# A change to a kernel

A Trainium2 kernel in raw Bass for eight cores. Each change is traced through the code before it is run; then its result is given, and at the end why.

## The inputs

From the reference program:

~~~python
D_MODEL = 1024
BATCH = 1
SEQ = 1024
DEPTH = 1
CHUNK = 64
EPS = 1e-6
SSM_HEADS = 16
SSM_HEAD_DIM = 64
SSM_WIDTH = SSM_HEADS * SSM_HEAD_DIM
SSM_GROUPS = 2
D_STATE = 128
SSM_CONV = 4
XBC_WIDTH = SSM_WIDTH + 2 * SSM_GROUPS * D_STATE
ATTN_HEADS = 16
KV_HEADS = 4
HEAD_DIM = 64
ATTN_WIDTH = ATTN_HEADS * HEAD_DIM
KV_WIDTH = KV_HEADS * HEAD_DIM
WINDOW = 128
WINDOW_CHUNKS = WINDOW // CHUNK
ROPE_DIMS = HEAD_DIM // 4
ROPE_THETA = 500000.0
MIX_WIDTH = SSM_WIDTH + ATTN_WIDTH
IN_WIDTH = SSM_WIDTH + XBC_WIDTH + SSM_HEADS + ATTN_WIDTH + 2 * KV_WIDTH
D_FF = 2816
FFN_CONV = 3
kernel_name = 'hymba_ssd_swa_sink_convglu_block'
_drawn_inputs = setup_inputs
def setup_inputs(seed: int = 0) -> dict:
    key = jax.random.key(seed)
    ks = jax.random.split(key, 20)
    f32 = jnp.float32
    x = jax.random.normal(ks[0], (BATCH, SEQ, D_MODEL), f32)
    offset = jax.random.randint(ks[1], (BATCH, 1), 0, 1024) * CHUNK
    positions = (offset + jnp.arange(SEQ)[None, :]).astype(jnp.int32)
    norm_mix = 1.0 + 0.02 * jax.random.normal(ks[2], (DEPTH, D_MODEL), f32)
    w_in = jax.random.normal(ks[3], (DEPTH, D_MODEL, IN_WIDTH), f32) * D_MODEL ** -0.5
    conv_w = jax.random.normal(ks[4], (DEPTH, SSM_CONV, XBC_WIDTH), f32) * SSM_CONV ** -0.5
    conv_b = 0.02 * jax.random.normal(ks[5], (DEPTH, XBC_WIDTH), f32)
    dt0 = jnp.exp(jax.random.uniform(ks[6], (DEPTH, SSM_HEADS), f32, np.log(1e-3), np.log(1e-1)))
    dt_bias = dt0 + jnp.log(-jnp.expm1(-dt0))
    a_log = jnp.log(jax.random.uniform(ks[7], (DEPTH, SSM_HEADS), f32, 1.0, 16.0))
    d_skip = 1.0 + 0.1 * jax.random.normal(ks[8], (DEPTH, SSM_HEADS), f32)
    ssm_norm = 1.0 + 0.02 * jax.random.normal(ks[9], (DEPTH, SSM_WIDTH), f32)
    q_norm = 1.0 + 0.02 * jax.random.normal(ks[10], (DEPTH, HEAD_DIM), f32)
    k_norm = 1.0 + 0.02 * jax.random.normal(ks[11], (DEPTH, HEAD_DIM), f32)
    sinks = 0.5 * jax.random.normal(ks[12], (DEPTH, ATTN_HEADS), f32)
    w_out = jax.random.normal(ks[13], (DEPTH, MIX_WIDTH, D_MODEL), f32) * MIX_WIDTH ** -0.5
    norm_ffn = 1.0 + 0.02 * jax.random.normal(ks[14], (DEPTH, D_MODEL), f32)
    w_ffn_in = jax.random.normal(ks[15], (DEPTH, D_MODEL, 2 * D_FF), f32) * D_MODEL ** -0.5
    ffn_conv_w = jax.random.normal(ks[16], (DEPTH, FFN_CONV, D_FF), f32) * FFN_CONV ** -0.5
    ffn_conv_b = 0.02 * jax.random.normal(ks[17], (DEPTH, D_FF), f32)
    w_ffn_out = jax.random.normal(ks[18], (DEPTH, D_FF, D_MODEL), f32) * D_FF ** -0.5
    return {'x': x, 'positions': positions, 'norm_mix': norm_mix, 'w_in': w_in,
            'conv_w': conv_w, 'conv_b': conv_b, 'dt_bias': dt_bias, 'a_log': a_log,
            'd_skip': d_skip, 'ssm_norm': ssm_norm, 'q_norm': q_norm, 'k_norm': k_norm,
            'sinks': sinks, 'w_out': w_out, 'norm_ffn': norm_ffn, 'w_ffn_in': w_ffn_in,
            'ffn_conv_w': ffn_conv_w, 'ffn_conv_b': ffn_conv_b, 'w_ffn_out': w_ffn_out}
def setup_inputs(seed=0):
    import zlib
    import numpy as np
    out = dict(_drawn_inputs(seed))
    spreads = {}
    factors = {'norm_mix': 2.829,
     'conv_b': 2.997,
     'ssm_norm': 4.523,
     'q_norm': 8.0,
     'k_norm': 8.0,
     'sinks': 8.0,
     'norm_ffn': 4.507,
     'ffn_conv_b': 6.382,
     'd_skip': 40.526}
    for name, (base, spread) in spreads.items():
        noise = np.random.default_rng([zlib.crc32(name.encode()), seed]).standard_normal(out[name].shape)
        drawn = base * np.exp(spread * noise) if base else spread * noise
        out[name] = __import__('jax').numpy.asarray(drawn.astype(out[name].dtype))
    for name, factor in factors.items():
        out[name] = (out[name] * factor).astype(out[name].dtype)
    return out
~~~

## The kernel

This version passes the check below. Parts that the changes do not touch are left out, as marked.

~~~python
import itertools
from contextlib import ExitStack
import numpy as np
import concourse.bass as bass
from concourse import mybir
F32 = mybir.dt.float32
F32R = mybir.dt.float32r
I32 = mybir.dt.int32
ACT = mybir.ActivationFunctionType
ALU = mybir.AluOpType
AX = mybir.AxisListType
NCORES = 8
P = 128
L = 1024
# ... lines 15 to 19 left out
SSM_H, SSM_P, SSM_G, STATE, SSM_CONV = 16, 64, 2, 128, 4
SSM_W = SSM_H * SSM_P
Q_H, KV_H, HD, CHUNK = 16, 4, 64, 64
GRP = Q_H // KV_H
ROPE = HD // 4
# ... lines 25 to 29 left out
KV0 = Q0 + Q_H * HD
D_FF = 2816
NF = D_FF // P
FFN_CONV = 3
BIG = 1e30
OWN = L // NCORES
HALO = FFN_CONV - 1
NE = OWN + HALO
E0 = L - NE
KEY0 = L - 2 * P
NKEY = L - KEY0
QPAD = 8
NQ, QC0 = OWN + QPAD, L - OWN - QPAD
CC0 = E0 - 4
NC_ = L - CC0
NCH = 256
NCHUNK = L // NCH
PRE_T = KEY0 // P
NBX = 2 * SSM_G + NK
EARLY_SLOTS = 8
SLOTS = 18
LOW_ROW = 32
SPREAD = LOW_ROW + SSM_H
GROUP = 4
NG = -(-NF // GROUP)
WIDTH = [min(GROUP, NF - g * GROUP) * P for g in range(NG)]
VALUES = [(g, i) for g in range(NG) for i in range(WIDTH[g] // P)]
# ... lines 57 to 62 stand in the diff
        FFN_ORDER.append(("gate", _f))
    if _f == DOWN_LAG + 1:
        FFN_ORDER.append(("down", 0))
    if _f + GROUP < NF:
        FFN_ORDER.append(("value", _f + GROUP))
    if _f > DOWN_LAG:
# ... lines 69 to 75 stand in the diff
UNITS = WINDOWS + BLOCKS + LATE_WINDOWS + [("attn", m) for m in range(NK)] + [("ssm", m) for m in range(NK)] + FFN_ORDER
UNIT = {name: n for n, name in enumerate(UNITS)}
NU = len(UNITS)
U_OUT = UNIT["attn", 0]
SPLIT = [UNIT[name] for name in BLOCKS] + [UNIT[name] for name in FFN_ORDER if name[0] != "gate"]
SPLIT_NO = {UNITS[u]: n for n, u in enumerate(SPLIT)}
NBUF = 3
def buf(n):
    return n % 2 if n < NB else (n - NB) % NBUF
NB = len(BLOCKS)
VEC, _n = {}, 0
for _name, _w in (("g_mix", NK), ("g_ffn", NK), ("g_ssm", NK), ("conv_w", NBX * SSM_CONV), ("conv_b", NBX), ("ffn_w", NF * FFN_CONV),
                  ("ffn_b", NF), ("gq", 1), ("gq_pair", 1), ("gk", 1), ("gk_pair", 1), ("dskip", NK), ("valid", NT), ("inv_freq", 1),
                  ("sink", 8), ("sink_halo", 1), ("dt_bias", SSM_H), ("a_log", SSM_H), ("key_mask", CHUNK)):
    VEC[_name] = slice(_n, _n + _w)
    _n += _w
NVEC = _n
CST, _n = {}, 0
for _name, _w in (("ident", P), ("ones", P), ("upto", P), ("after", P), ("half", 2), ("cap6", NE), ("cap7", NE), ("fold", SSM_H)):
    CST[_name] = slice(_n, _n + _w)
    _n += _w
NCST = _n
# ... lines 98 to 106 left out
    def link(self, ins, meanwhile=lambda: None):
# ... lines 108 to 111 left out
def over(ap, n):
    return ap.unsqueeze(1).to_broadcast([ap.shape[0], n, ap.shape[1]])
def each(ap, n):
    return ap.unsqueeze(2).to_broadcast([ap.shape[0], ap.shape[1], n])
def share(nc, ctx, *groups):
    size = lambda group: sum(-(-int(np.prod(shape[1:])) // 8) * 8 for _, shape, _ in group)
# ... lines 118 to 127 left out
def build():
# ... lines 129 to 133 left out
    pos_d = dram_in("pos", [P, NKEY], I32)
# ... lines 135 to 140 left out
    sb = lambda name, shape, dt=F32: ctx.enter_context(nc.sbuf_tensor(name, shape, dt))
    sem = lambda name: ctx.enter_context(nc.semaphore(name))
# ... lines 143 to 149 left out
    own = share(nc, ctx, [("qT", [P, 8 * NQ], F32), ("kT", [P, 2, NKEY], F32), ("vt", [P, 3, KV_H * HD], F32)],
                [("rs_e0", [P, NE], F32), ("rs_e1", [P, NE], F32), ("x_ext_sb", [P, NK, NE], F32)])
    qT, kT, vt, xn = (own[n] for n in ("qT", "kT", "vt", "x_ext_sb"))
# ... lines 153 to 169 left out
    ones_r, key_mask = sb("ones_r", [P, P], F32R), sb("key_mask", [P, CHUNK], F32R)
    scan_size = 2 * NT * P + 2 * 4 * NE + 2 * 2 * NE
    late = share(nc, ctx, [("x_sb", [P, NCHUNK, NK, NCH], F32)],
                 [("qraw", [P, 8 * NQ], F32), ("turns", [P, 2, NKEY], F32), ("ksq", [P, 2, NKEY], F32),
                  ("k_wide", [P, 8, HD], F32), ("cconv", [P, 2, NE], F32), ("rest_of_scan", [P, scan_size // 4], F32),
                  ("rest", [P, 2, NKEY], F32), ("kswap", [P, 2, NKEY], F32), ("qsq", [P, 8 * NQ], F32),
                  ("qswap", [P, 8 * NQ], F32)],
# ... lines 177 to 179 left out
    x_sb, aT, probT, turns, ksq, k_wide, cconv, rest, qraw, kswap, qsq, qswap = (
        late[n] for n in ("x_sb", "aT", "probT", "turns", "ksq", "k_wide", "cconv", "rest", "qraw", "kswap", "qsq", "qswap"))
    xall, W, Ce, prob = ([late[f"{n}{i}"] for i in range(2)] for n in ("xall", "W", "Ce", "prob"))
    three = share(nc, ctx,
# ... lines 184 to 189 left out
                  + [(f"vsb{n}", [P, GROUP * P], F32) for n in range(2)])
# ... lines 191 to 196 left out
    kraw, vraw = (before_b[:, n * 2 * NKEY:(n + 1) * 2 * NKEY].rearrange("p (m t) -> p m t", m=2) for n in range(2))
    posi, dtT = S[:, 0:NKEY].bitcast(I32), conv[1]
    wave, ang = (S[:, NKEY:3 * NKEY].rearrange("p (w t) -> p w t", w=2), S[:, 3 * NKEY:])
    spins = cb[:, :, :, :].rearrange("p g t n -> p (g t n)")[:, 0:2 * NKEY].rearrange("p (w t) -> p w t", w=2)
    craw = before_b[:, 4 * NKEY:4 * NKEY + 2 * NC_].rearrange("p (m t) -> p m t", m=2)
    x_sq = [sq.rearrange("p (k t) -> p k t", k=NK) for sq in (flat3(zy)[:, 0:NK * NCH], three["conv"][:, :, :].rearrange("p a b -> p (a b)"))]
    k_wave, q_wave = turns, rest[:, :, 0:NQ]
# ... lines 204 to 214 left out
    psum = lambda name, banks: ctx.enter_context(nc.psum_tensor(name, [P, banks, 512], F32))
    pa, pt, pu = psum("ps_proj", 4), psum("ps_turn", 2), psum("ps_attn", 2)
    ident, ones, upto, after, half, fold = (cst[:, CST[n]] for n in ("ident", "ones", "upto", "after", "half", "fold"))
# ... lines 218 to 223 left out
    chunk_cols = lambda i: slice(chunk(i) * NCH, (chunk(i) + 1) * NCH)
    h_chunk = lambda i, part, ks: hT[:, ks, part, chunk_cols(i)]
    h_full = x_sb[:, chunk(0)]
    k_half = [slice(0, NK // 2), slice(NK // 2, NK)]
# ... lines 228 to 231 left out
    marks = flat(pa[:, 2:, :]).rearrange("p (n c) -> p n c", c=P)
    heads_out = pa[:, 2, :]
    v_tiles = flat(pu[:, :, :]).rearrange("p (n c) -> p n c", c=P)
    k_sums_ps = pu[:, 1, NCH:NCH + 8]
    q_sums_ps = pu[:, 0, 8 * QPAD:8 * QPAD + 17]
    pair_bank = lambda p: pa[:, p % 4 if p < NPAIR else (p - NPAIR) % 2, :]
    decay_ps = pu[:, 1, 0:2 * NE]
    stat_cols = [slice(16, 17), slice(0, 8), slice(8, 16)]
    sink_of = [vec[:, VEC["sink_halo"]], vec[:, VEC["sink"]], vec[:, VEC["sink"]]]
    nsink_of = [nsink[:, 8:9], nsink[:, 0:8], nsink[:, 0:8]]
    part_q = [QPAD, CHUNK, CHUNK]
    part_at = [0, 8 * QPAD, 8 * QPAD + 8 * CHUNK]
    part_cols = lambda a: slice(part_at[a], part_at[a] + 8 * part_q[a])
    by_block = lambda ap, a: ap.rearrange("p (b q) -> p b q", q=part_q[a])
    part_wave = lambda a, w: over(q_wave[:, w, a and QPAD + (a - 1) * CHUNK:QPAD + a * CHUNK], 8)
    prob_of = [prob[1][:, 0:1, :], prob[0][:, :, :], prob[1][:, :, :]]
    marks_of = [marks[:, 0:1, :], marks, marks]
# ... lines 249 to 266 left out
    rest_sums, ones_set, later_done = sem("rest_sums"), sem("ones_set"), sem("later_done")
# ... lines 268 to 294 left out
    with ctx, nc.Block() as block:
        @block.sync
        def _(sp):
# ... lines 298 to 310 left out
            def swap_halves(dst, src, landed):
                for head in (0, HD):
                    for to, at in ((head, head + RH), (head + RH, head)):
                        sp.dma_start(dst[to:to + RH], src[at:at + RH]).then_inc(landed, 16)
# ... lines 315 to 328 left out
            for u in range(EARLY_SLOTS, NU):
# ... lines 330 to 333 left out
                if u == UNIT["z", 0]:
# ... lines 335 to 338 left out
                    swap_halves(qswap, qraw, q_swapped)
                unit(u)
            for n in range(2):
                cols = slice(n * 512, (n + 1) * 512)
# ... lines 343 to 346 left out
        def _(act):
            def split_hi(n):
                wait_raw(act, SPLIT[n])
                if PRIOR[n] is not None:
                    act.wait_ge(split_used, PRIOR[n] + 1)
                nc.scalar.activation(w_hi[buf(n)][:, :], raw[slot(SPLIT[n])][:, :], ACT.Copy).then_inc(w_hi_done, 1)
            def square_x(i):
                if i >= 2:
                    act.wait_ge(x_summed, i - 1)
                for h in range(2):
                    act.wait_ge(x_in[i + 1 if i else h], 16)
                    src = x_sb[:, chunk(i), k_half[h]] if i else first_half(h)
                    nc.scalar.activation(x_sq[i % 2][:, k_half[h]], src, ACT.Square).then_inc(x_squared, 1)
# ... lines 360 to 375 left out
            def gained(dst, src, gain, k, sem_):
                nc.scalar.activation(dst[:, k, :], src[:, k, :], ACT.Copy, scale=one(gain, k)).then_inc(sem_, 1)
# ... lines 378 to 380 left out
            def exps(a):
                cs = stat_cols[a]
                act.wait_ge(ntop_done, a + 1)
                for n in range(cs.stop - cs.start):
                    c = slice(cs.start + n, cs.start + n + 1)
                    nc.scalar.activation(prob_of[a][:, n, :], marks_of[a][:, n, :], ACT.Exp, bias=ntop[:, c], scale=q_rs[:, c], accum_out=row_sum[:, c])
                nc.scalar.activation(sink_exp[:, cs], sink_arg[:, cs], ACT.Exp).then_inc(exp_done, 1)
            def copy_probT(a):
                act.wait_ge(prob_turned, a + 1)
                n = 1 if a == 0 else 8
                nc.scalar.activation(probT[:, 0:n, :], marks[:, 0:n, :], ACT.Copy).then_inc(probT_done, 1)
# ... lines 392 to 418 left out
            def conv_gate(f):
# ... lines 420 to 422 left out
                nc.scalar.activation(cv[f % 2][:, :], gate_sb[f % 2][:, HALO:], ACT.Identity, bias=one("ffn_b", f),
# ... lines 424 to 427 left out
            def hidden_high(f):
                act.wait_ge(hidf_done, f + 1)
                if f >= DOWN_LAG:
                    act.wait_ge(split_used, SPLIT_NO["down", f - DOWN_LAG] + 1)
                nc.scalar.activation(hid[f % DOWN_LAG][:, 0], hidf[f % 2][:, :], ACT.Copy).then_inc(hid_hi, 1)
            def h2_high(m):
                nc.scalar.activation(h2s[:, m, 0, :], xn[:, m, HALO:], ACT.Copy, scale=one("g_ffn", m)).then_inc(h2_hi, 1)
            def copy_value(g):
                act.wait_ge(split_used, SPLIT_NO["value", max(v for v in range(NF) if VALUES[v][0] == g)] + 1)
                if g >= 2:
                    act.wait_ge(value_turned, g - 1)
                nc.scalar.activation(vsb[g % 2][:, 0:WIDTH[g]], pa[:, 2 + g % 2, 0:WIDTH[g]], ACT.Copy).then_inc(value_copied, 1)
# ... lines 440 to 457 left out
            split_hi(0)
            x_root(3)
            split_hi(1)
# ... lines 461 to 463 left out
            for b in range(2 + NK):
# ... lines 465 to 473 left out
                if b == 1:
                    act.wait_ge(v_turned, 1)
                    nc.scalar.activation(vt[:, :, :], flat(pu[:, :, :])[:, 0:3 * KV_H * HD].rearrange("p (r c) -> p r c", r=3), ACT.Copy).then_inc(v_done, 1)
                    act.wait_ge(c_conv, 1)
                    nc.scalar.activation(CT[:, :, :], cconv[:, :, :], ACT.Silu).then_inc(c_silu, 1)
                if b == 3:
                    wait_used(act, UNIT["q", 7])
                    nc.scalar.activation(qsq[:, :], qraw[:, :], ACT.Square).then_inc(q_sq, 1)
                if b in (5, 7, 9):
                    copy_probT((b - 5) // 2)
                if b == 2:
                    act.wait_ge(rest_sums, 1)
                    nc.scalar.activation(t4[:, 0:PRE_T, :], pa[:, 2, 0:PRE_T * SSM_H].rearrange("p (t h) -> p t h", h=SSM_H), ACT.Exp).then_inc(r_exp, 1)
# ... lines 487 to 489 left out
                if b + 2 < NB:
                    split_hi(b + 2)
# ... lines 492 to 503 left out
            nc.scalar.activation(zr, zr, ACT.Silu).then_inc(z_silu, 1)
            copy_state(7)
            for n, ks in enumerate((range(NK - 1), range(NK - 1, NK))):
                act.wait_ge(gated, n + 1)
                for k in ks:
                    gained(mixS, yv, "g_ssm", k, mixS_done)
                nc.scalar.activation(zr[:, ks.start:ks.stop, :], yv[:, ks.start:ks.stop, :], ACT.Square).then_inc(y_sq, 1)
            split_hi(NB)
            token_root(0)
            for m in range(NK):
                act.wait_ge(xn_done, m + 1)
                gained(h2, xn, "g_ffn", m, h2_done)
                nc.scalar.activation(zr[:, m, :], xn[:, m, :], ACT.Square).then_inc(xn_sq, 1)
                h2_high(m)
                if m in (1, 3):
                    split_hi(NB + (m + 1) // 2)
            token_root(1)
            copy_xnT(0)
            copy_xnT(1)
            split_hi(NB + 3)
            conv_gate(0)
            split_hi(NB + 4)
            copy_value(0)
# ... lines 527 to 535 stand in the diff
                if f == 2:
                    act.wait_ge(rs_turned, 1)
                    nc.scalar.activation(token_rs[:, :], rs_ps[:, 0:1], ACT.Copy).then_inc(token_rs_done, 1)
                silu_gate(f)
                if 3 <= f < TAIL:
                    split_hi(SPLIT_NO["down", f - 3])
                if f == TAIL:
                    split_hi(SPLIT_NO["down", AHEAD[f] + 1])
                if f == NF - 1:
                    split_hi(SPLIT_NO["down", f])
                hidden_high(f)
                if f == TAIL:
                    split_hi(SPLIT_NO["down", AHEAD[f] + 2])
                    copy_value(NG - 1)
        @block.gpsimd
        def _(pool):
            c = Chain(pool, pool_step)
            def inverse_root(dst, src, n):
                c.link(nc.gpsimd.tensor_tensor(dst, src, power[:, 0:n], ALU.pow))
            def add_squares(ks):
                for k in ks:
                    c.link(nc.gpsimd.tensor_tensor(zr[:, 0, :], zr[:, 0, :], zr[:, k, :], ALU.add))
            def spread_acs(j):
                if j >= 2:
                    pool.wait_ge(decay_mm, j - 1)
                nc.gpsimd.tensor_tensor(acsD[j % 2][0:SPREAD, :, :], over(acsT[0:SPREAD, :].bitcast(F32), 2), each(fold[0:SPREAD, 2 * j:2 * j + 2], NE), ALU.mult).then_inc(spread_done, 1)
            def scan_step(j):
                g = j // (NK // SSM_G)
                pool.wait_ge(c_exp, j + 1)
                nc.gpsimd.tensor_tensor(Ce[j % 2][:, :, :], Ce[j % 2][:, :, :], over(CT[:, g, :], 2), ALU.mult).then_inc(Ce_done, 1)
                if j + 2 < NK:
                    spread_acs(j + 2)
            def skip(j):
# ... lines 569 to 571 left out
                nc.gpsimd.tensor_scalar(xd[j % 2][:, :], conv[j % 2][:, E0:], one("dskip", j), None, ALU.mult).then_inc(xd_done, 1)
# ... lines 573 to 576 left out
            for b in range(2 + NK):
# ... lines 578 to 583 left out
                if b == 0:
# ... lines 585 to 589 left out
                    for dst, at, gain in ((k_wave, 0, "gk"), (q_wave, NKEY - NQ, "gq")):
# ... lines 591 to 594 left out
                    nc.gpsimd.tensor_copy(k_wide[:, :, :], each(k_rs[:, :], HD)).then_inc(k_widened, 1)
# ... lines 596 to 617 left out
        def _(dve):
            c = Chain(dve, vector_step)
            def split_lo(n):
                dve.wait_ge(w_hi_done, n + 1)
                nc.vector.tensor_tensor(w_lo[buf(n)][:, :], raw[slot(SPLIT[n])][:, :], w_hi[buf(n)][:, :].bitcast(F32), ALU.subtract).then_inc(w_lo_done, 1)
# ... lines 623 to 628 left out
                sq = x_sq[i % 2]
                dve.wait_ge(x_squared, 2 * i + 2)
                c.link(nc.vector.tensor_tensor(sq[:, 0:4], sq[:, 0:4], sq[:, 4:], ALU.add))
                c.link(nc.vector.tensor_tensor(sq[:, 0:2], sq[:, 0:2], sq[:, 2:4], ALU.add))
                nc.vector.tensor_tensor(sq[:, 0], sq[:, 0], sq[:, 1], ALU.add).then_inc(x_halved, 1)
            def h_low(i):
                for h in range(2):
                    dve.wait_ge(h_hi, 2 * i + h + 1)
                    if i:
                        for k in range(4 * h, 4 * h + 4):
                            ins = nc.vector.scalar_tensor_tensor(h_chunk(i, 1, k), x_sb[:, chunk(i), k], one("g_mix", k), h_chunk(i, 0, k).bitcast(F32), ALU.mult, ALU.subtract)
                    else:
                        ins = nc.vector.tensor_tensor(h_chunk(i, 1, k_half[h]), x_sb[:, chunk(i), k_half[h]], h_chunk(i, 0, k_half[h]).bitcast(F32), ALU.subtract)
                    ins.then_inc(h_lo, 1)
            def invert_rms(i):
                dve.wait_ge(rms_done, i + 1)
                nc.vector.reciprocal(rs_x[:, chunk_cols(i)], rs_x[:, chunk_cols(i)]).then_inc(rs_done, 1)
            def take(p):
                kind, m = PAIRS[p]
                c0, cols = COLUMNS[kind]
                ps, norm = two(pair_bank(p)[:, 0:2 * cols], cols), rs_x[:, c0:c0 + cols]
                wait_used(dve, UNIT[kind, m + 1])
# ... lines 651 to 661 stand in the diff
                nc.vector.tensor_tensor(dst, src, norm, ALU.mult).then_inc(taken, 1)
            def wave_angles():
                dve.wait_ge(pos_in, 16)
                c.link(nc.vector.tensor_scalar(ang[:, :], posi[:, :], one("inv_freq"), None, ALU.mult))
                for w, quarter in enumerate((0.0, 0.25)):
                    ins = nc.vector.tensor_scalar(spins[:, w], ang[:, :], float(1 / (2 * np.pi)), quarter, ALU.mult, ALU.add)
                c.link(ins)
                nearest = 1.5 * 2.0 ** 23
                c.link(nc.vector.tensor_scalar(spins[:, :, :], spins[:, :, :], nearest, None, ALU.add))
                c.link(nc.vector.tensor_scalar(spins[:, :, :], spins[:, :, :], nearest, None, ALU.subtract))
                left, src = 2 * np.pi, over(ang[:, :], 2)
                for n in range(4):
                    m, e = np.frexp(left)
                    piece = float(np.ldexp(np.floor(m * 256) / 256, e)) if n < 3 else float(np.float32(left))
                    left -= piece
                    c.link(nc.vector.scalar_tensor_tensor(wave[:, :, :], spins[:, :, :], -piece, src, ALU.mult, ALU.add))
                    src = wave[:, :, :]
                c.link(nc.vector.tensor_scalar(wave[:, 1], wave[:, 1], float(np.pi / 2), None, ALU.add))
                nc.vector.tensor_scalar(wave[:, :, :], wave[:, :, :], 3.1415925, -3.1415925, ALU.min, ALU.max).then_inc(angles, 1)
            def cosines():
                dve.wait_ge(waves_made, 2)
                nc.vector.tensor_tensor(kT[:, :, :], kraw[:, :, :], over(k_wave[:, 1, :], 2), ALU.mult).then_inc(k_cos, 1)
                dve.wait_ge(taken, NPAIR)
                for a in range(3):
                    nc.vector.tensor_tensor(by_block(qT[:, part_cols(a)], a), by_block(qraw[:, part_cols(a)], a), part_wave(a, 1), ALU.mult).then_inc(q_cos, 1)
            def k_finish():
                dve.wait_ge(k_swapped, 64)
                dve.wait_ge(k_cos, 1)
                c.link(nc.vector.tensor_tensor(kswap[:, :, :], kswap[:, :, :], over(k_wave[:, 0, :], 2), ALU.mult))
                c.link(nc.vector.tensor_tensor(kT[:, :, :], kT[:, :, :], kswap[:, :, :], ALU.add))
                dve.wait_ge(k_rs_turned, 1)
                nc.vector.tensor_tensor(kT[:, :, :], kT[:, :, :], two(pu[:, 0, :], NKEY), ALU.mult).then_inc(k_done, 1)
            def q_finish(a):
                q, other = qT[:, part_cols(a)], qswap[:, part_cols(a)]
                dve.wait_ge(q_swapped, 64)
                dve.wait_ge(q_cos, a + 1)
                c.link(nc.vector.tensor_tensor(by_block(other, a), by_block(other, a), part_wave(a, 0), ALU.mult))
# ... lines 699 to 724 left out
            def heads(a):
                dve.wait_ge(pv_mm, a + 1)
                if a == 0:
                    src, dst = heads_out[:, 0:8 * QPAD].rearrange("p (b q) -> p b q", q=QPAD)[:, :, QPAD - HALO:], aT[:, :, 0:HALO]
                else:
                    src, dst = heads_out.rearrange("p (b q) -> p b q", q=CHUNK), aT[:, :, HALO + (a - 1) * CHUNK:HALO + a * CHUNK]
                nc.vector.tensor_copy(dst, src).then_inc(aT_done, 1)
            def decays_begin():
                dts = pt[:, 0, 0:NT * SSM_H].rearrange("p (t h) -> p t h", h=SSM_H)
                dve.wait_ge(dt_turned, 1)
                c.link(nc.vector.tensor_tensor(t1[:, :, :], dts, over(vec[:, VEC["dt_bias"]], NT), ALU.add))
# ... lines 736 to 739 left out
            def decays_end():
# ... lines 741 to 750 left out
                nc.vector.scalar_tensor_tensor(dA[:, :, :], dt[:, :, :], -1.0, over(ea[:, :], NT), ALU.mult, ALU.mult).then_inc(dA_ready, 1)
            def decay_sums():
# ... lines 753 to 755 left out
                nc.vector.tensor_scalar(nacs[:, :, :], pa[:, 2, at:at + 2 * SSM_H].rearrange("p (t h) -> p t h", h=SSM_H), -1.0, None, ALU.mult)
                at += 2 * SSM_H + 2 * P - NE
                acs = pa[0:SSM_H, 2, at:at + NE]
# ... lines 759 to 762 left out
            def take_half(b, n):
# ... lines 764 to 769 left out
                cols = slice(n * 512, (n + 1) * 512)
                nc.vector.tensor_tensor(pre[:, SSM_CONV - 1 + cols.start:SSM_CONV - 1 + cols.stop], pa[:, n, :], rs_x[:, cols], ALU.mult).then_inc(pre_done, 1)
# ... lines 772 to 784 left out
            def read_x(j):
# ... lines 786 to 791 left out
                weights = wx[:, :, 2 * j:2 * j + 2].unsqueeze(3).to_broadcast([P, NT, 2, SSM_P])
# ... lines 793 to 805 left out
            def mix_weights(j):
# ... lines 807 to 809 left out
                nc.vector.tensor_tensor(W[j % 2][:, :, :, :], W[j % 2][:, :, :, :], cb[:, g].unsqueeze(2).to_broadcast([P, 2, 2, NE]), ALU.mult).then_inc(W_done, 1)
# ... lines 811 to 818 left out
            def gate_y(ks):
                nc.vector.tensor_tensor(yv[:, ks.start:ks.stop, :], yv[:, ks.start:ks.stop, :], zr[:, ks.start:ks.stop, :], ALU.mult).then_inc(gated, 1)
            def attn_add(m):
# ... lines 822 to 825 left out
                nc.vector.tensor_tensor(xn[:, m, :], pa[:, m % 4, 0:NE], xe[:, m, :], ALU.add).then_inc(attn_added, 1)
            def ssm_add(m):
                wait_used(dve, UNIT["ssm", m])
                c.link(nc.vector.tensor_tensor(ssm_part[m % 2][:, :], pa[:, m % 4, 0:NE], rs_e[0][:, :], ALU.mult))
                nc.vector.tensor_tensor(xn[:, m, :], ssm_part[m % 2][:, :], xn[:, m, :], ALU.add).then_inc(xn_done, 1)
            def read_gate(f):
# ... lines 832 to 834 left out
                nc.vector.tensor_tensor(gate_sb[f % 2][:, :], pa[:, f % 2, 0:NE], rs_e[1][:, :], ALU.mult).then_inc(gate_read, 1)
# ... lines 836 to 843 left out
            def hidden(f):
                g, i = f // GROUP, f % GROUP
# ... lines 846 to 848 left out
            def h2_low(m):
                dve.wait_ge(h2_hi, m + 1)
                nc.vector.tensor_tensor(h2s[:, m, 1, :], h2[:, m, HALO:], h2s[:, m, 0, :].bitcast(F32), ALU.subtract).then_inc(h2_lo, 1)
            def hidden_low(f):
                dve.wait_ge(hid_hi, f + 1)
                nc.vector.tensor_tensor(hid[f % DOWN_LAG][:, 1], hidf[f % 2][:, :], hid[f % DOWN_LAG][:, 0].bitcast(F32), ALU.subtract).then_inc(hid_lo, 1)
            nc.vector.memset(eps[:, :], EPS).then_inc(eps_set, 1)
            c.link(nc.vector.memset(power_one[:, :], 1.0))
            nc.vector.tensor_copy(ones_r[:, :], power_one[:, :].to_broadcast([P, P])).then_inc(ones_set, 1)
            scale_x()
            halve_x(0)
            h_low(0)
            dve.wait_ge(vec_in, 16)
            wave_angles()
            halve_x(1)
            dve.wait_ge(wdt_in, 16)
            nc.vector.tensor_tensor(wdt_gained[:, :, :], wdt[:, :, :], each(vec[:, VEC["g_mix"]], 32), ALU.mult).then_inc(wdt_scaled, 1)
            h_low(1)
            invert_rms(0)
            take(0)
            halve_x(2)
            take(1)
# ... lines 871 to 876 stand in the diff
            halve_x(3)
            take(5)
            h_low(3)
            split_lo(0)
            take(6)
            invert_rms(2)
            split_lo(1)
            x_dead(dve)
            nc.vector.tensor_copy(key_mask[:, :], vec[:, VEC["key_mask"]])
            nc.vector.tensor_scalar(nsink[:, :], vec[:, VEC["sink"].start:VEC["sink_halo"].stop], -1.0, None, ALU.mult)
            nc.vector.memset(pre[:, 0:SSM_CONV - 1], 0.0)
            invert_rms(3)
            for p in range(7, NPAIR):
                take(p)
            dve.wait_ge(rs_done, NCHUNK)
            dve.wait_ge(dt_mm, NCHUNK)
            nc.vector.tensor_tensor(dtT, flat(pt[:, :, :]), rs_x[:, :], ALU.mult).then_inc(dt_copied, 1)
            for b in range(2 + NK):
                if b == 3:
                    decay_sums()
                take_half(b, 0)
                if b == 1:
# ... lines 899 to 904 left out
                if b == 0:
                    dve.wait_ge(k_ss, 1)
                    nc.vector.tensor_scalar(k_ms[:, :], k_sums_ps, 1.0 / HD, EPS, ALU.mult, ALU.add).then_inc(k_ms_done, 1)
# ... lines 908 to 911 left out
                if b == 3:
                    dve.wait_ge(q_ss, 1)
                    nc.vector.tensor_scalar(q_ms[:, :], q_sums_ps, HD * EPS, None, ALU.add).then_inc(q_ms_done, 1)
# ... lines 915 to 937 left out
                if b + 2 < NB:
                    split_lo(b + 2)
# ... lines 940 to 954 left out
            attn_add(2)
            y_add(7)
            dve.wait_ge(y_done, 8)
            gate_y(range(NK - 1, NK))
            for m in range(3, NK):
                attn_add(m)
            split_lo(NB)
            invert_token_rms(0)
            for m in range(NK):
                ssm_add(m)
                if m:
                    h2_low(m - 1)
                if m in (2, 4):
                    split_lo(NB + m // 2)
            h2_low(NK - 1)
            invert_token_rms(1)
            read_gate(0)
            split_lo(NB + 3)
            convolve_gate(0)
            split_lo(NB + 4)
            for f in range(NF):
                if f:
# ... lines 977 to 985 stand in the diff
                    split_lo(SPLIT_NO["down", f - 3])
                if f == TAIL:
                    split_lo(SPLIT_NO["down", AHEAD[f] + 1])
                    split_lo(SPLIT_NO["down", AHEAD[f] + 2])
                if f == NF - 1:
                    split_lo(SPLIT_NO["down", f])
            hidden_low(NF - 1)
            dve.wait_ge(token_rs_done, 1)
            dve.wait_ge(xnT_done, 2)
            for n, (made, done) in enumerate(((left_made, o_left), (split_used, o_right))):
                cols = slice(n * 512, (n + 1) * 512)
                dve.wait_ge(made, len(SPLIT) if n else 1)
                nc.vector.scalar_tensor_tensor(o[:, cols], pu[:, n, :], token_rs[:, :], xnT[:, cols], ALU.mult, ALU.add).then_inc(done, 1)
        @block.tensor
        def _(pe):
            mm, turn = nc.tensor.matmul, nc.tensor.transpose
            def project(u, ps, tokens, ready=None):
                s = slot(u)
                wait_raw(pe, u)
                for k in range(NK):
                    if ready is not None:
                        pe.wait_ge(ready, k + 1)
                    ins = mm(ps, raw[s][:, k * P:(k + 1) * P], tokens(k), start=k == 0, stop=k == NK - 1)
                ins.then_inc(used, 1)
            def windows(p):
                c0, n = COLUMNS[WINDOWS[2 * p][0]]
                if p >= 4:
                    pe.wait_ge(taken, p - 3)
                for u in (2 * p, 2 * p + 1):
                    project(u, pair_bank(p)[:, u % 2 * n:(u % 2 + 1) * n], lambda k: h_full[:, k, c0 - KEY0:c0 - KEY0 + n], None if u else x_scaled)
# ... lines 1016 to 1025 left out
            def sum_x(i):
# ... lines 1027 to 1029 left out
                if not i:
                    pe.wait_ge(ones_set, 1)
                mm(x_sums[i], ones_r[:, :].bitcast(F32), x_sq[i % 2][:, 0], start=True, stop=True).then_inc(x_summed, 1)
            def turn_v():
# ... lines 1034 to 1036 left out
                for r in range(3):
                    for m in range(2):
                        ins = turn(v_tiles[:, 2 * r + m, :], vraw[:, m, r * CHUNK:r * CHUNK + P], ident)
                ins.then_inc(v_turned, 1)
            def k_sums():
# ... lines 1042 to 1044 left out
                for t in range(2):
                    for m in range(2):
                        at = t * 4 + m * 2
                        ins = mm(k_sums_ps[:, at:at + 2], ksq[:, m, t * P:(t + 1) * P], half, start=True, stop=True)
                ins.then_inc(k_ss, 1)
            def turn_k_rs():
                pe.wait_ge(k_widened, 1)
                pe.wait_ge(v_done, 1)
                for t in range(2):
                    for m in range(2):
                        at = t * 4 + m * 2
                        ins = turn(pu[:, 0, m * NKEY + t * P:m * NKEY + (t + 1) * P], flat(k_wide[:, at:at + 2, :]), ident)
                ins.then_inc(k_rs_turned, 1)
            def q_sums():
                pe.wait_ge(q_sq, 1)
                pe.wait_ge(k_done, 1)
                for a in (1, 2):
                    for b in range(4):
                        at = stat_cols[a].start + b
                        mm(q_sums_ps[:, at:at + 5:4], qsq[:, part_at[a] + b * P:part_at[a] + (b + 1) * P], half, start=True, stop=True)
                for m in range(2):
                    for s in range(2):
                        j = 2 * m + s
                        ins = mm(q_sums_ps[32 * j:32 * j + 32, 16:17], qsq[:, 32 * m:32 * m + 32], half[:, s:s + 1], start=True, stop=True)
                ins.then_inc(q_ss, 1)
            def scores(a):
                if a == 0:
                    pe.wait_ge(q_done, 3)
# ... lines 1073 to 1090 stand in the diff
                pe.wait_ge(prob_done, a + 1)
                for n in range(1 if a == 0 else 8):
                    ins = turn(marks[:, n, :], prob_of[a][:, n, :], ident)
                ins.then_inc(prob_turned, 1)
            def values(a):
                pe.wait_ge(probT_done, a + 1)
                for m, i in itertools.product(range(2), range(2 if a else 1)):
                    for s in range(2):
                        rows, j = slice(s * HD, (s + 1) * HD), 2 * m + s
                        v, at = vt[:, a, j * HD:(j + 1) * HD], (4 * m + 2 * i) * CHUNK
                        if a == 0:
                            ins = mm(heads_out[rows, 32 * m:32 * m + 32], v, probT[:, 0, 32 * j:32 * j + 32], start=True, stop=True)
                        else:
                            ins = mm(heads_out[rows, at:at + P], v, probT[:, 4 * s + 2 * m + i, :], start=True, stop=True)
                ins.then_inc(pv_mm, 1)
            def dt_chunk(i):
                if i:
                    pe.wait_ge(wdt_scaled, 1)
                    pe.wait_ge(x_in[i + 1], 16)
                else:
                    pe.wait_ge(x_scaled, NK)
                    pe.wait_ge(wdt_in, 16)
                c = chunk(i)
                for k in range(NK):
                    rows = slice(k % 4 * 32, (k % 4 + 1) * 32)
                    ins = mm(pt[rows, c // 2, c % 2 * NCH:(c % 2 + 1) * NCH], (wdt_gained if i else wdt)[:, k, :], x_sb[:, c, k, :], start=k < 4, stop=k >= 4)
                ins.then_inc(dt_mm, 1)
            def turn_dt():
                pe.wait_ge(dt_copied, 1)
                for t in range(NT):
                    ins = mm(pt[:, 0, t * SSM_H:(t + 1) * SSM_H], dtT[:, t * P:(t + 1) * P], fold, start=True, stop=True)
                ins.then_inc(dt_turned, 1)
            def sum_decays(part):
                cols = lambda t0, t1: dA[:, t0:t1, :].rearrange("p t h -> p (t h)")
                ps, n = pa[:, 2, :], PRE_T * SSM_H
                if not part:
                    pe.wait_ge(dA_ready, 1)
                    pe.wait_ge(taken, NPAIR)
                    mm(ps[:, 0:n], after, cols(0, PRE_T), start=True, stop=False)
                    pe.wait_ge(later_done, 1)
                    mm(ps[:, 0:n - SSM_H], ones, later[:, :, :].rearrange("p t h -> p (t h)"), start=False, stop=True).then_inc(rest_sums, 1)
                    return
                pe.wait_ge(r_exp, 1)
                mm(ps[:, n:n + 2 * SSM_H], upto, cols(PRE_T, NT), start=True, stop=False)
                n += SSM_H
                mm(ps[:, n:n + SSM_H], ones, cols(PRE_T, PRE_T + 1), start=False, stop=True)
                n += SSM_H
                mm(ps[0:SSM_H, n:n + P], cols(PRE_T, PRE_T + 1), upto, start=True, stop=True)
                mm(ps[0:SSM_H, n + P:n + 2 * P], cols(PRE_T + 1, NT), upto, start=True, stop=False)
                mm(ps[0:SSM_H, n + P:n + 2 * P], cols(PRE_T, PRE_T + 1), ones, start=False, stop=True).then_inc(sums, 1)
            def block_half(b, n):
# ... lines 1142 to 1149 left out
                for wt, part_ in PASSES:
                    if wt == "lo" and n == 0:
                        pe.wait_ge(w_lo_done, b + 1)
                    for k in range(NK):
                        ins = mm(pa[:, n, :], weights[wt][:, k * P:(k + 1) * P], hT[:, k, part_, n * 512:(n + 1) * 512],
# ... lines 1155 to 1165 left out
            def b_times_c(g):
                pe.wait_ge(tile_read, g + 1)
                pe.wait_ge(c_silu, 1)
                for t in range(2):
                    ins = mm(pt[:, 0, t * NE:(t + 1) * NE], conv[g % 2][:, KEY0 + t * P:KEY0 + (t + 1) * P], CT[:, g, :], start=True, stop=True)
                ins.then_inc(cb_mm, 1)
            def state(j):
                g = j // (NK // SSM_G)
                pe.wait_ge(tile_read, j + 3)
                for t in range(PRE_T):
                    ins = mm(pt[:, 0, 0:STATE], bt[:, t, g, :], xall[j % 2][:, t, :], start=t == 0, stop=t == PRE_T - 1)
                ins.then_inc(st_mm, 1)
            def repeat_decays(j):
# ... lines 1179 to 1182 left out
                else:
                    pe.wait_ge(k_done, 1)
                    pe.wait_ge(ones_set, 1)
                mm(decay_ps, ones_r[:, :], flat(acsD[j % 2][:, :, :]), start=True, stop=True).then_inc(decay_mm, 1)
            def scan_out(j):
# ... lines 1188 to 1194 left out
                halves = [(pu[h * SSM_P:(h + 1) * SSM_P, 0, 0:NE], slice(h * SSM_P, (h + 1) * SSM_P), h) for h in range(2)]
                for t in range(2):
                    for ps, rows, h in halves:
                        mm(ps, xall[j % 2][:, PRE_T + t, rows], W[j % 2][:, t, h], start=t == 0, stop=False)
                for ps, rows, h in halves:
                    ins = mm(ps, S[:, j * P + h * SSM_P:j * P + (h + 1) * SSM_P], Ce[j % 2][:, h], start=False, stop=True)
                ins.then_inc(y_mm, 1)
            def sum_tokens(n):
                pe.wait_ge(e_added, n + 1)
                mm(e_sums, ones, zr[:, 0, :], start=True, stop=True).then_inc(e_summed, 1)
            def attn_out(m):
# ... lines 1206 to 1210 left out
                project(U_OUT + m, pa[:, m % 4, 0:NE], lambda k: aT[:, k, :])
            def ssm_out(m):
# ... lines 1213 to 1216 left out
                project(UNIT["ssm", m], pa[:, m % 4, 0:NE], lambda k: mixS[:, k, :], None if m else mixS_done)
            def turn_token_rs():
                pe.wait_ge(e_rs_done, 2)
                turn(rs_ps, rs_e[1][:, HALO:], ident).then_inc(rs_turned, 1)
            def turn_xn(m):
                pe.wait_ge(xn_done, m + 1)
                turn(pu[:, m // 4, (m % 4) * P:(m % 4 + 1) * P], xn[:, m, HALO:], ident).then_inc(xn_turned, 1)
            def gate(f):
# ... lines 1225 to 1228 left out
                project(UNIT["gate", f], pa[:, f % 2, 0:NE], lambda k: h2[:, k, :], None if f else h2_done)
            def value(v):
                g, i = VALUES[v]
                n, width = SPLIT_NO["value", v], WIDTH[g]
# ... lines 1233 to 1238 left out
                for wt, part_ in PASSES:
# ... lines 1240 to 1242 left out
                    for j in range(per):
# ... lines 1244 to 1246 left out
                        ins = mm(pa[:, 2 + g % 2, 0:width], h2s[:, k, part_, :], w[:, j * width:(j + 1) * width],
                                 start=i == 0 and wt == "hi" and part_ == 0 and j == 0, stop=k == NK - 1 and wt == "lo")
                ins.then_inc(split_used, 1)
            def turn_value(g):
                pe.wait_ge(value_copied, g + 1)
                if g == 0:
                    pe.wait_ge(e_rms, 2)
                elif g == 1:
                    pe.wait_ge(token_rs_done, 1)
                else:
                    pe.wait_ge(hidf_done, GROUP * (g - 1))
                for i in range(WIDTH[g] // P):
                    ins = turn(pt[:, g % 2, i * P:(i + 1) * P], vsb[g % 2][:, i * P:(i + 1) * P], ident)
                ins.then_inc(value_turned, 1)
            def down(f):
                n_, last = SPLIT_NO["down", f], f == NF - 1
                pe.wait_ge(w_hi_done, n_ + 1)
                pe.wait_ge(hid_hi, f + 1)
                if f == 0:
                    pe.wait_ge(xnT_done, 2)
                passes = [(n, o_) for n in range(3) for o_ in range(2)]
                for n, o_ in passes[:2] + sorted(passes[2:], key=lambda pass_: pass_[1]) if last else passes:
                    if o_ == 0 and n == 1:
                        pe.wait_ge(w_lo_done, n_ + 1)
                    if o_ == 0 and n == 2:
                        pe.wait_ge(hid_lo, f + 1)
                    tok, w = ((0, w_hi), (0, w_lo), (1, w_hi))[n]
                    ins = mm(pu[:, o_, :], hid[f % DOWN_LAG][:, tok], w[buf(n_)][:, o_ * 512:(o_ + 1) * 512], start=f == 0 and n == 0, stop=last and n == 2)
# ... lines 1275 to 1283 stand in the diff
            windows(2)
            sum_x(1)
            dt_chunk(0)
            dt_chunk(1)
            dt_chunk(2)
            windows(3)
            sum_x(2)
            windows(4)
            windows(5)
            windows(6)
            dt_chunk(3)
            sum_x(3)
            for b in range(2 + NK):
                block_half(b, 0)
                if b == 0:
                    k_sums()
                if b == 1:
                    turn_v()
                if b == 2:
                    turn_k_rs()
                if b in (2, 3):
                    b_times_c(b - 2)
                if b == 2:
# ... lines 1307 to 1350 left out
            for v in range(GROUP + 1):
                value(v)
            for f in range(NF):
# ... lines 1354 to 1359 left out
                if f and f + GROUP < NF:
                    value(f + GROUP)
                if f == 1:
                    turn_value(0)
                if f and f % GROUP == 0:
                    turn_value(f // GROUP)
                if f > DOWN_LAG:
                    down(f - DOWN_LAG)
            for f in range(NF - DOWN_LAG, NF):
                down(f)
    return nc
def constants():
# ... lines 1372 to 1377 left out
    cst[r, CST["half"].start + r // HD] = 1.0
    cst[r[r % 32 < SSM_H], CST["fold"].start + r[r % 32 < SSM_H] % 32] = 1.0
    for t, name in enumerate(("cap6", "cap7")):
        cst[:, CST[name]] = np.where(KEY0 + t * P + r[:, None] <= E0 + np.arange(NE)[None, :], BIG, -BIG)
    return cst
def kernel(x, positions, norm_mix, w_in, conv_w, conv_b, dt_bias, a_log, d_skip, ssm_norm, q_norm, k_norm, sinks, w_out,
# ... lines 1384 to 1389 left out
    head_cols = np.concatenate([np.arange(h * HD, (h + 1) * HD) for two in q_heads for h in two])
    first_col = {"k": KV0, "v": KV0 + KV_H * HD, "C": XBC0 + SSM_W + SSM_G * STATE, "B": XBC0 + SSM_W, "x": XBC0, "z": 0}
# ... lines 1392 to 1394 left out
    for kind, n in UNITS:
        cols = slice(n * P, (n + 1) * P)
# ... lines 1397 to 1408 left out
        else:
            g, i = VALUES[n]
            per = D // WIDTH[g]
            tile = w_ffn_in[i * per * P:(i + 1) * per * P, D_FF + g * GROUP * P:D_FF + g * GROUP * P + WIDTH[g]]
# ... lines 1413 to 1424 left out
    vec[:, VEC["ffn_w"]] = arr(ffn_conv_w)[0].reshape(FFN_CONV, NF, P).transpose(2, 1, 0).reshape(P, NF * FFN_CONV)
    vec[:, VEC["ffn_b"]] = by_part(ffn_conv_b)
    d = np.arange(P) % HD
# ... lines 1428 to 1434 left out
    for c in range(2):
        for m in range(2):
            for i in range(2):
                vec[:, VEC["sink"].start + 4 * c + 2 * m + i] = s[GRP * (2 * m + c) + 2 * i + r // CHUNK]
    vec[:, VEC["sink_halo"].start] = s[GRP * (r // 32) + r % 32 // QPAD]
# ... lines 1440 to 1444 left out
    for core in range(NCORES):
# ... lines 1446 to 1452 left out
        in_maps.append({
            "x": x_chunks[:-1], "x_last": np.concatenate([own, np.broadcast_to(vec[:, VEC["g_mix"]], (2, P, NK))], axis=2),
            "x_ext": np.ascontiguousarray(xw[E0:].T.reshape(NK, P, NE).transpose(1, 0, 2)),
            "pos": np.ascontiguousarray(np.broadcast_to(pos_padded[core * OWN + KEY0:core * OWN + L], (P, NKEY))),
# ... lines 1457 to 1459 left out
~~~

## The check

Each version is built for the chip and then run in the instruction-level simulator with its race detector on. The run must end, and the outputs must be finite and agree with the reference within bounds. A version can fail by a data race, a semaphore race, a deadlock, NaN or inf, wrong values, a read of memory that it has not written, or a refusal by the build. The simulator fills memory that was never written with NaN and refuses most reads of bytes that still belong to an earlier tile.

## Change 1, to the kernel above

~~~diff
--- before.py
+++ after.py
@@ -57,6 +57,8 @@
 DOWN_LAG = 4
 TAIL = NF - 1 - GROUP
 AHEAD = dict(zip(range(TAIL, NF), (NF - 8, NF - 5, NF - 4, NF - 3, NF - 2)))
+AFTER_GATE = [(f + 1 + GROUP,) * (f < TAIL) for f in range(NF)]
+AFTER_GATE[0:2] = [(GROUP + 1, GROUP + 2), ()]
 FFN_ORDER = [("gate", 0)] + [("value", i) for i in range(GROUP + 1)]
 for _f in range(1, NF + DOWN_LAG):
     if _f < NF:
@@ -69,7 +71,7 @@
         FFN_ORDER.append(("down", _f - DOWN_LAG))
 WINDOWS = [("k", 0), ("k", 1), ("v", 0), ("v", 1), ("C", 0), ("C", 1)] + [("q", n) for n in range(8)]
 LATE_WINDOWS = [("z", n) for n in range(8)]
-COLUMNS = {"k": (KEY0, NKEY), "v": (KEY0, NKEY), "C": (CC0, NC_), "q": (QC0, NQ), "z": (E0, NE)}
+COLUMNS = {"k": (KEY0, NKEY), "v": (KEY0, NKEY), "C": (CC0, NC_), "q": (E0, NE), "z": (E0, NE)}
 NPAIR = len(WINDOWS) // 2
 PAIRS = (WINDOWS + LATE_WINDOWS)[::2]
 BLOCKS = [("B", g) for g in range(SSM_G)] + [("x", j) for j in range(NK)]
@@ -527,9 +529,9 @@
             for f in range(NF):
                 if f:
                     conv_gate(f)
-                if f < TAIL:
-                    split_hi(SPLIT_NO["value", f + 1 + GROUP])
-                else:
+                for v in AFTER_GATE[f]:
+                    split_hi(SPLIT_NO["value", v])
+                if f >= TAIL:
                     split_hi(SPLIT_NO["down", AHEAD[f]])
                 if (f + 1) % GROUP == 0 and f + 1 < TAIL:
                     copy_value((f + 1) // GROUP)
@@ -651,11 +653,11 @@
                 if p == 0:
                     dve.wait_ge(rs_done, 1)
                 if kind == "q":
-                    halo = by_block(qraw[:, part_cols(0)], 0)[:, m:m + 2, :]
-                    nc.vector.tensor_tensor(halo, ps[:, :, 0:QPAD], over(norm[:, 0:QPAD], 2), ALU.mult)
+                    halo = by_block(qraw[:, part_cols(0)], 0)[:, m:m + 2, QPAD - HALO:]
+                    nc.vector.tensor_tensor(halo, ps[:, :, 0:HALO], over(norm[:, 0:HALO], 2), ALU.mult)
                     dst = qraw[:, part_at[1]:].rearrange("p (a m c) -> p m a c", a=2, m=8)[:, m:m + 2]
-                    norm = norm[:, QPAD:].rearrange("p (a c) -> p a c", c=CHUNK).unsqueeze(1).to_broadcast([P, 2, 2, CHUNK])
-                    src = ps[:, :, QPAD:].rearrange("p m (a c) -> p m a c", c=CHUNK)
+                    norm = norm[:, HALO:].rearrange("p (a c) -> p a c", c=CHUNK).unsqueeze(1).to_broadcast([P, 2, 2, CHUNK])
+                    src = ps[:, :, HALO:].rearrange("p m (a c) -> p m a c", c=CHUNK)
                 else:
                     dst = {"k": kraw, "v": vraw, "C": craw, "z": zr}[kind][:, m:m + 2, :]
                     src, norm = ps, over(norm, 2)
@@ -871,6 +873,7 @@
             take(2)
             h_low(2)
             first_chunk_dead(dve)
+            nc.vector.memset(by_block(qraw[:, part_cols(0)], 0)[:, :, 0:QPAD - HALO], 1.0)
             take(3)
             take(4)
             invert_rms(1)
@@ -977,9 +980,9 @@
                     read_gate(f)
                     hidden_low(f - 1)
                     convolve_gate(f)
-                if f < TAIL:
-                    split_lo(SPLIT_NO["value", f + 1 + GROUP])
-                else:
+                for v in AFTER_GATE[f]:
+                    split_lo(SPLIT_NO["value", v])
+                if f >= TAIL:
                     split_lo(SPLIT_NO["down", AHEAD[f]])
                 hidden(f)
                 if 3 <= f < TAIL:
@@ -1073,18 +1076,21 @@
                     pe.wait_ge(acs_done, 1)
                 else:
                     pe.wait_ge(aT_done, a)
-                for s in range(2):
-                    rows = slice(s * HD, (s + 1) * HD)
-                    for m in range(2):
-                        if a == 0:
+                halves = [(s, slice(s * HD, (s + 1) * HD)) for s in range(2)]
+                if a == 0:
+                    for s, rows in halves:
+                        for m in range(2):
                             j = 2 * m + s
                             ins = mm(marks[32 * j:32 * j + 32, 0, :], qT[rows, 32 * m:32 * m + 32], kT[rows, m, 0:P], start=True, stop=True)
-                            continue
+                else:
+                    for m in range(2):
                         for i in range(2):
-                            n = 4 * s + 2 * m + i
-                            qs, ks = part_at[a] + (2 * m + i) * P, a * CHUNK
-                            ins = mm(marks[:, n, :], qT[rows, qs:qs + P], kT[rows, m, ks:ks + P], start=a == 2 or n % 4 == 0, stop=a == 2)
-                    if a == 1:
+                            for s, rows in halves:
+                                n = 4 * s + 2 * m + i
+                                qs, ks = part_at[a] + (2 * m + i) * P, a * CHUNK
+                                ins = mm(marks[:, n, :], qT[rows, qs:qs + P], kT[rows, m, ks:ks + P], start=a == 2 or n % 4 == 0, stop=a == 2)
+                if a == 1:
+                    for s in range(2):
                         ins = mm(marks[:, 4 * s:4 * s + 4, 0:CHUNK], ones_r[:, :], over(key_mask[:, :], 4), start=False, stop=True)
                 ins.then_inc(s_mm, 1)
             def turn_probs(a):
@@ -1275,9 +1281,6 @@
                     if last and n == 2 and o_ == 0:
                         ins.then_inc(left_made, 1)
                 ins.then_inc(split_used, 1)
-            pe.wait_ge(ones_set, 1)
-            for _ in range(19):
-                mm(pa[:, 3, :], ones_r[:, :], over(ones_r[:, :], 4), start=True, stop=True)
             windows(0)
             sum_x(0)
             windows(1)
~~~

### Trace

1. The hunks, in order.
 - `AFTER_GATE`: new list of which value splits follow each gate.
 - `COLUMNS["q"]`: from (QC0, NQ) = (888, 136) to (E0, NE) = (894, 130).
 - Scalar loop: `split_hi` of values comes from the list; semaphores `w_hi_done`, `split_used`; buffers `w_hi[buf]`.
 - `take`: the halo write narrows to the last 2 of 8 columns, and the main part starts at HALO.
 - Vector: a `memset` of the first 6 halo columns in `qraw`, after `first_chunk_dead(dve)`.
 - Vector loop: `split_lo` follows the list; `w_lo_done`, `w_lo`.
 - `scores`: loop order becomes m, i, s; banks 2 and 3 of `pa`; `key_mask` products moved behind.
 - Tensor queue: the wait on `ones_set` and 19 products into `pa` bank 3 are removed.

2. The list. NF = 22, GROUP = 4, TAIL = 17. For f = 0 it holds (5, 6), for f = 1 it is (), for f = 2 it is (7,), for f = 16 it is (21,), and for f >= 17 it is (). Values 5 to 21 each occur once. Is the issue order still that of SPLIT? FFN_ORDER yields value 0..4, then value 5, 6, 7, 8, down 0, value 9, down 1. The engine loops give f=0: v5, v6; f=2: v7; f=3: v8, then down 0 through `split_hi(SPLIT_NO["down", f - 3])`; f=4: v9, down 1. Counts and indices agree, so `w_hi_done >= n + 1` still means split n.

3. Can moving value 6 one trip earlier lock up? Its number is NB+6 and its buffer is 6 % 3 = 0, last used by value 3. The definition of `PRIOR` is left out; the natural prior is NB+3, so the wait is `split_used >= NB+4`. The Scalar queue has already passed `copy_value(0)`, which waits for exactly `SPLIT_NO["value", 3] + 1`. That count comes from `for v in range(GROUP + 1): value(v)` on the Tensor queue, whose split needs up to value 3, which brings that count, go up to NB+3, all issued earlier on both engines. The wait is therefore already met.

4. The raw tile of value 6: in FFN_ORDER it stands at index 9 (gate 0, v0..4, gate 1, v5, gate 2, v6). With 18 slots the earlier tenant is 18 units back, in the attn units (9 - 18 = -9, one before the eight ssm units). It is consumed well before. The load queue runs in unit order, and gate 2's slot was held by an ssm unit, also consumed. No cycle arises.

5. `split_lo` of value 6 on Vector waits for `w_hi_done >= NB+7`. It comes before `hidden(0)`. `hidden(0)` needs `turn_value(0)`, which follows value 5 on the Tensor queue; value 5 needs `w_lo` number NB+5, issued just before. `w_lo[0]` was read by value 3, finished per step 3. At f = 3, `copy_value(1)` waits for value 7, split at f = 2. The tail branch `if f >= TAIL` covers the same trips as the old else.

6. The q columns. `windows` takes `h_full[:, k, 126:256]`, since c0 - KEY0 = 894 - 768; the end is exactly NCH. The output pair occupies 2*130 = 260 fp32 of a 512 bank. In `take`, `ps` is [P, 2, 130], `norm` is `rs_x[:, 894:1024]`. The halo destination is [P, 2, 2] with source [P, 2, 2]. The rest is 128 columns = 2*64 for both `src` and `norm`, and `dst` is [P, 2, 2, 64]. Shapes agree. Is the token alignment right? Formerly column 6 of the padded window was 888 + 6 = 894; now column 0 is 894 and lands at QPAD - HALO = 6. Column 2 is token 896 = L - OWN, the start of part 1. Correct.

7. Do the pads get a value before they are read? Readers are `cosines`, the Square into `qsq`, `swap_halves(qswap, qraw, ...)` and, through `qT`, `scores(0)`. The memset covers all 8 blocks' columns 0..5 with 1.0, and takes 3..6 write m = 0, 2, 4, 6, columns 6..7. All 64 are written. A pad row has mean square 1, so the root and softmax are finite, and `heads(0)` discards it by `QPAD - HALO:`. Softmax is per row, so kept rows are unaffected.

8. Is the memset ordered against those readers? It carries no increment, but the Vector queue is strict FIFO as the Trainium skill states on PSUM, and `taken` increments from takes 3..6 follow it. The old halo write too stood ahead of a `taken` increment, without an increment of its own. `cosines` waits for `taken` at NPAIR = 7. The lines before the qswap loads and some before the Square are left out, yet they already had to cover take 6.

9. Is the memset ordered against the old tenant? `qraw` shares bytes with `x_sb` from offset 0: 8*136*4 = 4352 bytes, inside memory chunk 0 of 8192 bytes. `chunk(0)` must be 3, because `h_full` is indexed from KEY0 = 768, so the q windows do not read these bytes. Chunk 0's readers are Scalar squares and high parts, Vector `h_low`, and Tensor `dt_chunk`. The memset stands behind `first_chunk_dead(dve)`, but before the `wait_used(dve, UNIT["q", 1])` in `take(3)`. That wait implied the Tensor reads in `dt_chunk(1)` and `dt_chunk(2)`, which precede `windows(3)`. If `first_chunk_dead` left those reads to `take(3)`, the memset would race. Its body is left out. Its name and place say it covers every reader of that chunk, and nothing printed shows otherwise; this stays the main open point.

10. `scores(1)`. Order of n is now 0, 4, 1, 5, 2, 6, 3, 7. `marks` n 0..3 lie in bank 2 and 4..7 in bank 3. `start` is set for n = 0 and n = 4, the first in each bank; the others find cleared bits and overwrite disjoint columns. No later start clears a bank before the mask products, which add with start=False onto set bits. For a = 2 each product starts, and nothing accumulates afterwards.

11. Row tiles: s = 0 uses rows 0..63 and s = 1 rows 64..127, so neighbours can now run concurrently. The Trainium skill (PSUM) warns of two row tiles writing one bank. Here s = 0 always writes bank 2 and s = 1 bank 3, so neighbours never share a bank. The a = 0 branch keeps its order and writes different quadrants. The last `ins` carries `s_mm`, and products complete in order.

12. Removed warm-up. Who still waits for `ones_set` before reading `ones_r`? `sum_x(0)` has `pe.wait_ge(ones_set, 1)`, and it precedes every other use on that queue. The removed products incremented nothing. Bank 3's next product, in `windows(3)`, has start at k = 0, so neither data nor bits are inherited.

13. Weighing. No fault is established. Schedules, counts, shapes and bank use all close on printed lines. The riskiest new access is the `qraw` memset over `x_sb` chunk 0, closed by `first_chunk_dead(dve)` directly before it, whose body is unseen; if it fails, a data race is the form. The forecast is that the version passes.

Verdict before the run: it passes the check (chance of passing: 85 in 100).

### Result

The version passed the check.

## Why change 1 passed

A near version read memory that it had not written, or went out of bounds:

~~~text
RuntimeError: Attempt to read data for sbuf tensor qraw (id: 62) accessed memory that's potentially conflicting with
  - x_sb (line 126, 
~~~

From that version to this one:

~~~diff
--- before.py
+++ after.py
@@ -874,4 +874,5 @@
             h_low(2)
             first_chunk_dead(dve)
+            nc.vector.memset(by_block(qraw[:, part_cols(0)], 0)[:, :, 0:QPAD - HALO], 1.0)
             take(3)
             take(4)
~~~

The place most likely to break is the left edge of the halo queries. Projecting from `E0` gives 2 halo columns per block instead of 8, so `take` now writes only `[:, m:m + 2, QPAD - HALO:]`. Blocks 0 to 7 keep 6 columns each, 48 in all, that no projection writes.

Later code still reads the full width: `qsq` is the Square of `qraw[:, :]`, `swap_halves(qswap, qraw, q_swapped)` copies it, and `cosines()` reads `part_cols(0)`. `qraw` shares its bytes with `x_sb` in `late`. The near version lacks only the `memset` of `[:, :, 0:QPAD - HALO]`, and its message reports a read of `qraw` conflicting with `x_sb`. The unwritten pads still belonged to `x_sb`. The message does not name the reading instruction.

The memset gives all 48 columns a finite 1.0 under the name `qraw`, ahead of takes 3 to 6 on Vector, after `first_chunk_dead(dve)`. `heads(0)` later keeps only `QPAD - HALO:`, so the pads never reach `aT`. In the kernel before the change, `take` wrote all 8 columns, `ps[:, :, 0:QPAD]`. The deciding rule comes from the check: the simulator refuses most reads of bytes that still belong to an earlier tile. What the chip would do with the leftover bytes is not run.

The trace in hindsight. Step 7 decided it: it asked who writes the pads, counted columns 0 to 5 for the memset and 6 to 7 for the takes, and listed full-width readers.

Step 4 is false in "gate 2's slot was held by an ssm unit": gate 2 has index 8, and 8 - 18 = -10 is attn 6, since the ssm units are -8 to -1. The conclusion stands.

Step 4 also assumes the left-out `slot`, step 3 the left-out `PRIOR`. Step 8 relies partly on left-out waits, and step 9 guesses the body of `first_chunk_dead`. The pass settles step 9's open race for the simulator, and no more than that. Step 12 takes bank 3's next product from `windows(3)` while the place of `x_sums` is not printed. Step 13 therefore says too much in "all close on printed lines": the slot and buffer schedules and this bank use rest on lines left out.

To carry over. When a change narrows what is written into a padded buffer that shares bytes with an earlier tensor, list every reader that still covers the full width and find who writes the remainder under the new name. Then check that this write comes after the last reader of the old tensor's bytes that it overwrites.
